# A change to a kernel

A Trainium2 kernel in Tile. Each change is traced through the code before it is run; then its result is given, and at the end why.

## The inputs

From the reference program:

~~~python
D_MODEL = 1024
BATCH = 1
SEQ = 256
DEPTH = 1
N_MIXERS = 2
D_FF = 4 * D_MODEL
EPS = 1e-6
GLA_HEADS = 4
GLA_DK = D_MODEL // 2
GLA_DV = D_MODEL
GLA_HEAD_K = GLA_DK // GLA_HEADS
GLA_HEAD_V = GLA_DV // GLA_HEADS
GLA_GATE_RANK = 16
GLA_GATE_NORM = 16.0
GLA_CHUNK = 64
GLA_IN = 2 * GLA_DK + 2 * GLA_DV + GLA_GATE_RANK
FOX_HEADS = 16
FOX_HEAD_DIM = D_MODEL // FOX_HEADS
FOX_BLOCK = 128
FOX_IN = 3 * D_MODEL + FOX_HEADS + D_MODEL
DEPTH_2 = 2
GRID_W = 64
CTX_LEN = 256
N_MIXERS_2 = 4
HEAD_DIM = 64
ROPE_THETA = 10000.0
NA_HEADS = 16
NA_WIN_H = 8
NA_WIN_W = 16
GQA_HEADS = 16
GQA_KV_HEADS = 4
SWA_HEADS = 16
SWA_KV_HEADS = 2
SWA_WINDOW = 128
Q_BLOCK = 128
LRU_WIDTH = D_MODEL
LRU_BLOCKS = 16
LRU_BLOCK_DIM = LRU_WIDTH // LRU_BLOCKS
CONV_WIDTH = 4
LRU_C = 8.0
FFN_HIDDEN = ((8 * D_MODEL + 2) // 3 + 255) // 256 * 256
N_MOD = 6
MASK_VALUE = -1e30
N_NA_LAYERS = (DEPTH_2 + 3) // N_MIXERS_2
N_GQA_LAYERS = (DEPTH_2 + 2) // N_MIXERS_2
def setup_inputs(seed=0):
    out = dict(first_inputs(seed))
    for name, value in second_inputs(seed + 1).items():
        if name != "x":
            out[name + "_2"] = value
    return out
def setup_inputs(seed=0):
    import zlib
    import numpy as np
    out = dict(_drawn_inputs(seed))
    spreads = {}
    factors = {'norm_mix_2': 8.0,
     'norm_ffn_2': 6.633,
     'norm_final_2': 2.713,
     'na_rpb_2': 8.0,
     'gqa_q_gain_2': 8.0,
     'gqa_k_gain_2': 8.0}
    for name, (base, spread) in spreads.items():
        noise = np.random.default_rng([zlib.crc32(name.encode()), seed]).standard_normal(out[name].shape)
        drawn = base * np.exp(spread * noise) if base else spread * noise
        out[name] = __import__('jax').numpy.asarray(drawn.astype(out[name].dtype))
    for name, factor in factors.items():
        out[name] = (out[name] * factor).astype(out[name].dtype)
    return out
~~~

## The kernel

This version passes the check below. Parts that the changes do not touch are left out, as marked.

~~~python
from contextlib import ExitStack
import numpy as np
import concourse.bass as bass
import concourse.tile as tile
from concourse import mybir
from concourse._compat import with_exitstack
F32 = mybir.dt.float32
F32R = mybir.dt.float32r
BF16 = mybir.dt.bfloat16
U8 = mybir.dt.uint8
AF = mybir.ActivationFunctionType
ALU = mybir.AluOpType
AX = mybir.AxisListType
P = 128
D = 1024
KD = D // P
S = 256
N2 = 2 * S
NT = S // P
EPS = 1e-6
NEG = -3.0e38
NF = 4096 // P
FH = 2816
NFT = FH // P
HALF = NFT // 2
LEVELS = (1, 2, 4, 8, 16, 32, 64)
C_IDENT, C_TRI, C_COS, C_SIN, C_END = 0, 128, 256, 384, 512
# ... lines 28 to 61 left out
UNITS = _units()
SLOT = {s: i for i, s in enumerate(dict.fromkeys(UNITS))}
@with_exitstack
def net(ctx, tc, x, xt, vecs, gk_w, gk_up, gk_b, g_onorm, wst, final_norm, ctx_in, ctx_t, ada, ada_b, cvec,
        norm_final, rpb, q_gain, k_gain, cmat, cmask, out):
    nc = tc.nc
    V, A, G, T = nc.vector, nc.scalar, nc.gpsimd, nc.tensor
    sb = ctx.enter_context(tc.tile_pool(name="sb", bufs=1))
    ps = ctx.enter_context(tc.tile_pool(name="ps", bufs=1, space=bass.MemoryType.PSUM))
    dr = ctx.enter_context(tc.tile_pool(name="dr", bufs=1, space=bass.MemoryType.DRAM))
    ctr = [0]
    def nm(s):
        ctr[0] += 1
        return f"{s}_{ctr[0]}"
    NT2 = 58
    NW = 12
    def t2(shape, dt=F32):
        return sb.tile([P] + shape, dt, tag="t", bufs=NT2, name=nm("t"))
    def p4(shape, dt=F32):
        return sb.tile([P] + shape, dt, tag="w", bufs=NW, name=nm("p"))
    def col(n=8):
        return sb.tile([P, n], F32, tag="c", bufs=40, name=nm("c"))
    def bank(dt=F32):
        return ps.tile([P, 512], dt, tag="bank", bufs=8, name=nm("b"))
    def const(shape, name, dt=F32):
        return sb.tile(shape, dt, name=name)
# ... lines 88 to 99 left out
    def bcast_row(dst, src, lo, n):
        nc.sync.dma_start(out=dst, in_=bass.AP(tensor=src.tensor, offset=src.offset + lo, ap=[[0, P], [1, n]]))
    raws, convs = {}, {}
    wpos = [0, 0, 0]
    cap = [3]
    def w_load(upto):
        while wpos[0] < min(upto, len(UNITS)):
            raw = sb.tile([P, 1024], F32, tag="raw", bufs=5, name=nm("raw"))
            nc.sync.dma_start(out=raw, in_=wst[SLOT[UNITS[wpos[0]]]])
            raws[wpos[0]] = raw
            wpos[0] += 1
    def w_split(upto):
        while wpos[1] < min(upto, len(UNITS)):
            i = wpos[1]
            raw = raws.pop(i)
            n = 512 if UNITS[i][0] == "h" and UNITS[i][1] == "ffn_out0" and (UNITS[i][2] % HALF) == HALF - 1 else 1024
            h = sb.tile([P, 1024], F32R, tag="w", bufs=NW, name=nm("wh"))
            l = sb.tile([P, 1024], F32R, tag="w", bufs=NW, name=nm("wl"))
            A.copy(out=h[:, :n], in_=raw[:, :n])
            V.tensor_tensor(out=l[:, :n], in0=raw[:, :n], in1=h[:, :n], op=ALU.subtract)
            convs[i] = (h, l)
            wpos[1] += 1
    def wnext(kind):
        i = wpos[2]
        assert UNITS[i][:len(kind)] == kind, (UNITS[i], kind)
        wpos[2] += 1
        w_load(max(i + 1, wpos[1]) + 4)
        w_split(i + 1)
        while wpos[1] < len(UNITS) and wpos[1] - wpos[2] + 1 < cap[0]:
            w_load(wpos[1] + 4)
            w_split(wpos[1] + 1)
        return convs.pop(i)
    def mm3(o, lh, ll, rh, rl, first, last):
        T.matmul(o, lhsT=lh, rhs=rh, start=first, stop=False)
        T.matmul(o, lhsT=ll, rhs=rh, start=False, stop=False)
        T.matmul(o, lhsT=lh, rhs=rl, start=False, stop=last)
    def inv_root(o, ms, n, eps=EPS):
        G.tensor_scalar(out=ms, in0=ms, scalar1=eps, scalar2=None, op0=ALU.add)
        G.tensor_tensor(out=o, in0=ms, in1=mhalf[:, 0:n], op=ALU.pow)
    def root_of(ms):
        V.scalar_tensor_tensor(out=ms[:, 2:3], in0=ms[:, 0:1], scalar=EPS, in1=ms[:, 1:2], op0=ALU.add, op1=ALU.add)
        G.tensor_tensor(out=ms[:, 3:4], in0=ms[:, 2:3], in1=mhalf[:, 0:1], op=ALU.pow)
        return ms[:, 3:4]
    def rstd_of(halves):
        junk = [t2([512]), t2([512])]
        ms = col()
        for hf in range(2):
            A.activation(out=junk[hf], in_=halves[hf], func=AF.Square, scale=1.0 / 32.0,
                         accum_out=ms[:, hf:hf + 1])
        return root_of(ms), junk
    def normed(halves):
        r, xn = rstd_of(halves)
        for hf in range(2):
            V.tensor_scalar(out=xn[hf], in0=halves[hf], scalar1=r, scalar2=None, op0=ALU.mult)
        return xn
    def to_T(*args):
        for _ in to_T_steps(*args):
            pass
    def to_T_steps(xns, dst, t0, scale=None, bias=None):
        n = P * len(xns)
        for k in range(KD):
            pt = bank()
            for i, xn in enumerate(xns):
                T.transpose(out=pt[:, i * P:(i + 1) * P], in_=xn[k // 4][:, (k % 4) * P:(k % 4 + 1) * P],
                            identity=ident)
            h, l = dst[k][0][:, t0:t0 + n], dst[k][1][:, t0:t0 + n]
            if scale is None:
                A.copy(out=h, in_=pt[:, :n])
                V.tensor_tensor(out=l, in0=pt[:, :n], in1=h, op=ALU.subtract)
            elif bias is None:
                A.activation(out=h, in_=pt[:, :n], func=AF.Copy, scale=scale[:, k:k + 1])
                V.scalar_tensor_tensor(out=l, in0=pt[:, :n], scalar=scale[:, k:k + 1], in1=h,
                                       op0=ALU.mult, op1=ALU.subtract)
            else:
                r = t2([n])
                if k % 2:
                    A.activation(out=r, in_=pt[:, :n], func=AF.Identity, scale=scale[:, k:k + 1],
                                 bias=bias[:, k:k + 1])
                else:
                    V.tensor_scalar(out=r, in0=pt[:, :n], scalar1=scale[:, k:k + 1], scalar2=bias[:, k:k + 1],
                                    op0=ALU.mult, op1=ALU.add)
                A.copy(out=h, in_=r)
                V.tensor_tensor(out=l, in0=r, in1=h, op=ALU.subtract)
            yield
    def new_T(n=KD):
        ts_ = [t2([2, S], F32R) for _ in range(n)]
        return [(z[:, 0, :], z[:, 1, :]) for z in ts_]
    def new_T2():
        return [(t2([N2], F32R), t2([N2], F32R)) for _ in range(KD)]
    def xs(X, k, t0, n):
        return X[k][0][:, t0:t0 + n], X[k][1][:, t0:t0 + n]
    def mm_f(o, u, X, k, t0, n, first, last):
        h, l = u
        mm3(o, h[:, k * P:(k + 1) * P], l[:, k * P:(k + 1) * P], *xs(X, k, t0, n), first, last)
    def mm_r(acs, u, xp, t, first, last):
        h, l = u
        for hf in range(2):
            c = slice(hf * 512, (hf + 1) * 512)
            mm3(acs[hf], xp[0][:, t * P:(t + 1) * P], xp[1][:, t * P:(t + 1) * P], h[:, c], l[:, c], first, last)
    def mm_h(o, u, j, xp, t, first, last):
        h, l = u
        c = slice(j * 512, (j + 1) * 512)
        mm3(o, xp[0][:, t * P:(t + 1) * P], xp[1][:, t * P:(t + 1) * P], h[:, c], l[:, c], first, last)
# ... lines 203 to 205 left out
    def mod(L, ci, v):
        assert (L, v) in ready
        return modc[(L, ci, v)]
    site = [0]
    def ada_jobs(jobs):
        steps = [(L, v, both, k) for L, v, both in jobs for k in range(KD)]
        loaded = {}
        def load(n):
            if n < len(steps):
                L, v, _, k = steps[n]
                loaded[n] = sb.tile([P, D], F32, tag="ada", bufs=2, name=nm("a"))
                nc.sync.dma_start(out=loaded[n], in_=ada[(L * 6 + v) * KD + k])
        later = []
        def advance():
            for z in list(later):
                if z[0] < site[0]:
                    z[0] = site[0]
                    if next(z[1], "end") == "end":
                        later.remove(z)
# ... lines 225 to 243 left out
    def ada_finish(L, v, n_c):
# ... lines 245 to 251 left out
        if v in (2, 5):
            yield
            for ci in range(n_c):
                grows[(L, ci, v)] = dr.tile([D], F32, name=nm("row"))
# ... lines 256 to 260 left out
    def load_gates(L, v):
        for ci in range(2):
            for half in range(2):
                if (L, ci, v) in grows:
                    gates[(L, ci, v, half)] = t2([512])
                    bcast_row(gates[(L, ci, v, half)], grows[(L, ci, v)], 512 * half, 512)
    def run(gen, n=1):
        for _ in range(n):
            next(gen, None)
    def ada_run(gen, n=1):
        site[0] += 1
        for _ in range(n):
            f = next(gen, None)
        if f is not None:
            f()
# ... lines 276 to 278 left out
    gkT, gkup, gkbias = t2([S]), t2([512]), t2([512])
    in_order = tc.manual_schedule(engines={mybir.EngineType.SP, mybir.EngineType.Activation, mybir.EngineType.DVE})
    in_order.__enter__()
    for n in range(KD // 2):
        nc.sync.dma_start(out=xraw[n], in_=xt[:, 2 * n:2 * n + 2, :])
# ... lines 284 to 287 left out
        for hf in range(2):
# ... lines 289 to 310 left out
    def later_operands():
        for n in range(2):
            mf = t2([4, P])
            m = min(4, len(LEVELS) - 4 * n)
            nc.sync.dma_start(out=mf[:, 0:m, :], in_=cmask[:, 4 * n:4 * n + m, :])
            G.tensor_copy(out=masks[:, 4 * n:4 * n + m, :], in_=mf[:, 0:m, :])
        bcast_row(gon, g_onorm, 0, 256)
    def conditioning():
        nc.sync.dma_start(out=bcol, in_=ada_b)
        for ci in range(2):
            bcast_row(crow[ci], cvec, ci * D, D)
    rx = [col() for _ in range(NT)]
    def norm_factors():
        for t in range(NT):
            r, _ = rstd_of(xin[t])
            G.tensor_copy(out=rx[t][:, 0:1], in_=r)
            G.tensor_tensor(out=rx[t][:, 1:2], in0=r, in1=r, op=ALU.mult)
            G.tensor_scalar(out=rx[t][:, 2:3], in0=r, scalar1=1.0 / 16.0, scalar2=None, op0=ALU.mult)
    qT, kT, bT = [[t2([2, S]) for _ in range(2)] for _ in range(3)]
    las, zs, es = [], [t2([512]) for _ in range(NT)], [t2([512]) for _ in range(NT)]
    def decay_sums(t):
        pb = bank()
        for h in range(4):
            T.matmul(pb[:, h * P:(h + 1) * P], lhsT=las[t][:, h * P:(h + 1) * P], rhs=tri, start=True, stop=True)
        for h in range(2):
            A.copy(out=bT[h][:, :, t * P:(t + 1) * P],
                   in_=pb[:, h * S:(h + 1) * S].rearrange("p (h t) -> p h t", h=2))
    for f in range(8):
# ... lines 339 to 370 left out
        if f == 5:
            later_operands()
            cap[0] = 5
        if f == 7:
            decay_sums(0)
    in_order.__exit__(None, None, None)
    in_order = tc.manual_schedule(engines={mybir.EngineType.Activation})
    in_order.__enter__()
    AT = [t2([4, P]) for _ in range(NT)]
    ATc = t2([4, P])
    ident4 = ident.rearrange("p (o t) -> p o t", o=1).to_broadcast([P, 4, P])
    def level_diag():
        yield
        for t in range(NT):
            pd = bank()
            sl = slice(t * P, (t + 1) * P)
            for h in range(4):
                T.matmul(pd[:, h * P:(h + 1) * P], lhsT=kT[h // 2][:, h % 2, sl], rhs=qT[h // 2][:, h % 2, sl],
                         start=True, stop=True)
            V.tensor_tensor(out=AT[t], in0=pd.rearrange("p (h t) -> p h t", h=4), in1=ident4, op=ALU.mult)
    def level(li):
# ... lines 392 to 408 left out
        for t in range(NT):
            pl = bank()
            for h in range(4):
                o = (h % 2) * S + t * P
                X = xf[h // 2][1][:, o:o + P]
# ... lines 414 to 435 left out
    def core_step():
        if open_:
            run(open_.pop(0))
        if core:
            open_.append(core.pop(0))
            run(open_[-1])
    vtok = []
    ac = [[bank() for _ in range(2)] for _ in range(NT)]
    for k in range(KD):
        u = wnext(("r", "w_in", k))
        for t in range(NT):
            mm_r(ac[t], u, xT[k], t, k == 0, k == KD - 1)
        if k == 0:
            decay_sums(1)
        if k == 2:
            conditioning()
        if k == 5:
            cap[0] = 3
        core_step()
    for t in range(NT):
        d = [t2([512]) for _ in range(2)]
        for hf in range(2):
# ... lines 458 to 463 left out
    def gate_half(hf, between):
        ac = [bank() for _ in range(NT)]
        for kp in range(4):
            u = wnext(("h", "w_in", 2 * kp, 2048 + 512 * hf))
            for j in range(2):
                k = 2 * kp + j
                for t in range(NT):
                    mm_h(ac[t], u, j, xT[k], t, k == 0, k == KD - 1)
            between(kp)
        for t in range(NT):
# ... lines 474 to 481 left out
        for hf in range(2):
# ... lines 483 to 494 left out
    def gated_heads(t, hf):
        for h in (2 * hf, 2 * hf + 1):
            vs = slice((h % 2) * 256, (h % 2 + 1) * 256)
            V.scalar_tensor_tensor(out=ys[t][hf][:, vs], in0=ost[t][hf][:, vs], scalar=sums[t][1][:, h:h + 1],
                                   in1=sg[t][hf][:, vs], op0=ALU.mult, op1=ALU.mult)
    yT = new_T()
    def heads_T(ks):
        for k in ks:
            pt = bank()
            for t in range(NT):
                T.transpose(out=pt[:, t * P:(t + 1) * P], in_=ys[t][k // 4][:, (k % 4) * P:(k % 4 + 1) * P],
                            identity=ident)
            h, l = yT[k]
            A.copy(out=h, in_=pt[:, :S])
            V.tensor_tensor(out=l, in0=pt[:, :S], in1=h, op=ALU.subtract)
# ... lines 510 to 514 left out
    def second(kp):
        if kp == 0:
            for t in range(NT):
                heads_out(t)
            for t in range(NT):
                gated_heads(t, 0)
        if kp == 2:
            heads_T(range(4))
        if kp in (1, 3):
            ada_run(adaA)
    gate_half(1, second)
    in_order.__exit__(None, None, None)
    def residual(res, ac):
        for hf in range(2):
            V.tensor_tensor(out=res[hf], in0=ac[hf], in1=res[hf], op=ALU.add)
    ac = [[bank() for _ in range(2)] for _ in range(NT)]
    late = []
    for k in range(KD):
# ... lines 533 to 536 left out
        if k < KD - 5:
            for t in range(NT):
                mm_r(ac[t], u, yT[k], t, k == 0, False)
        else:
            late.append((k, u))
    heads_T(range(4, KD))
    hT = new_T()
    for t in range(NT):
        for k, u in late:
            if (t, k) == (1, KD - 1):
                to_T([xin[0]], hT, 0, vc[:, V_FFN0, :])
            mm_r(ac[t], u, yT[k], t, False, k == KD - 1)
        residual(xin[t], ac[t])
    late.clear()
    def tok_up(src, us, finish):
        for t in range(NT):
            o = bank()
            for kp in range(4):
                if t == 0:
                    if kp == 3:
                        to_T([xn[1]], src, P, *finish[1:])
                    us.append(wnext(finish[0]))
                for j in range(2):
                    mm_h(o, us[kp], j, src[2 * kp + j], t, kp + j == 0, kp + j == 4)
            yield t, o
    def tok_T(r, t, zs):
        pt = bank()
        for i in range(len(zs)):
            T.transpose(out=pt[:, i * P:(i + 1) * P], in_=r[:, i * P:(i + 1) * P], identity=ident)
        for i, z in enumerate(zs):
            h, l = [y[:, t * P:(t + 1) * P] for y in z]
            A.copy(out=h, in_=pt[:, i * P:(i + 1) * P])
            V.tensor_tensor(out=l, in0=pt[:, i * P:(i + 1) * P], in1=h, op=ALU.subtract)
# ... lines 570 to 572 left out
    for t, o in tok_up(hT, us, (("h", "ff1"), vc[:, V_FFN0, :])):
# ... lines 574 to 576 left out
        toks.append(r)
    us.clear()
    ac = [[bank() for _ in range(2)] for _ in range(NT)]
    for t in range(NT):
        r, _ = rstd_of(xin[t])
        rr.append(col())
        G.tensor_tensor(out=rr[t][:, 0:1], in0=r, in1=r, op=ALU.mult)
    def ctx_tiles():
        ts_ = []
        for t in range(NT):
            c = [t2([512]) for _ in range(2)]
            for hf in range(2):
                nc.sync.dma_start(out=c[hf], in_=ctx_in[t * P:(t + 1) * P, hf * 512:(hf + 1) * 512])
            ts_.append(c)
        return ts_
# ... lines 592 to 614 left out
    def up1():
        u = wnext(("f", "ff1"))
        pu = bank()
        for k in range(KD):
            mm_f(pu[:, :S], u, hT, k, 0, S, k == 0, k == KD - 1)
        r = t2([S])
        A.activation(out=r, in_=pu[:, :S], func=AF.Relu)
        A.activation(out=r, in_=r, func=AF.Square)
        z = t2([2, S], F32R)
        A.copy(out=z[:, 0, :], in_=r)
        V.tensor_tensor(out=z[:, 1, :], in0=r, in1=z[:, 0, :], op=ALU.subtract)
        return z[:, 0, :], z[:, 1, :]
# ... lines 627 to 631 left out
    def na_bias(head):
        if head < 16:
            biases[head] = t2([NT, S])
            nc.sync.dma_start(out=biases[head], in_=rpb[head])
    for f in range(NF):
# ... lines 637 to 640 left out
        for t in range(NT):
            mm_r(ac[t], u, cur, t, f == 0, f == NF - 1)
        if f < 20:
            ada_run(adaA) if f % 4 != 3 else None
        elif f < 28:
            run(adaA, 8)
            ada_run(adaB) if f % 4 != 3 else None
        if f == 16:
# ... lines 649 to 651 left out
        elif f == 20:
            aT = new_T2()
            ctx_T = ctx_parts(rc, mod(0, 1, 1), mod(0, 1, 0))
            run(ctx_T)
        elif f > 20:
            run(ctx_T)
    na_bias(0)
    na_bias(1)
# ... lines 660 to 662 left out
    for hf in range(2):
        bcast_row(fnb[hf], final_norm, 512 * hf, 512)
    for t in range(NT):
        for hf in range(2):
            V.scalar_tensor_tensor(out=lat[t][hf], in0=ac[t][hf], scalar=rr[t][:, 0:1], in1=lat[t][hf],
                                   op0=ALU.mult, op1=ALU.add)
        r, _ = rstd_of(lat[t])
        for hf in range(2):
# ... lines 671 to 674 left out
    def v_half(hf, tiles, units=None, between=None):
        ac = {t: bank() for t in tiles}
        for kp in range(4):
# ... lines 678 to 682 left out
            for j in range(2):
                k = 2 * kp + j
                for t in tiles:
                    mm_h(ac[t], u, j, aT[k], t, k == 0, k == KD - 1)
            if tiles[0] == 0 or hf == 0 and kp < 3:
                ada_run(adaB)
# ... lines 689 to 807 left out
    def staged(units, fill, done):
        live, after = [], []
        for n in range(len(units) + 8):
            if after and next(after[0], "end") == "end":
                after.pop(0)
                if after:
                    next(after[0], None)
            if n < len(units):
                g = units[n]()
                next(g, None)
                live.append((n, g))
            fill(n)
            keep = []
            for m, g in sorted(live, key=lambda z: -z[0]):
                if m == n or next(g, "end") != "end":
                    keep.append((m, g))
                else:
                    after += done(m)
            live = keep
        assert not live
        for g in after:
            run(g, 9)
    for _ in na_proj(0):
        pass
    order = [(pr, e, kind) for pr in range(KD) for e in range(2) for kind in (2, 0, 1)]
    oc_acc = {}
    def oproj_ctx():
        ac = [bank() for _ in range(2)]
        oc_acc[0] = ac
        for kp in range(4):
            u = wnext(("h", "na_o", 2 * kp, 0))
            for j in range(2):
                k = 2 * kp + j
                while oT[k] is None:
                    yield
                for t in range(2):
                    mm_h(ac[t], u, j, oT[k], 2 + t, k == 0, k == KD - 1)
                    yield
    def chain():
        for pr in range(1, KD):
            yield from na_proj(pr)
        yield from oproj_ctx()
    steps = chain()
    run(steps, 5)
    def fill(n):
        if n < len(order):
            run(steps, (n + 1) * 16 // 6 - n * 16 // 6 if n < 40 else 2)
        if n % 6 == 0:
            ada_run(adaB, 100 if n == 36 else 1)
        if n == 42:
            load_gates(0, 2)
    def done(m):
        pr, r = divmod(m, 6)
        return [na_pv(pr)] if r == 5 else []
    staged([lambda z=z: na_unit(*z) for z in order], fill, done)
    def gated(res, acs, L, ci, v, hf):
        tmp = t2([512])
        V.tensor_tensor(out=tmp, in0=acs, in1=gates[(L, ci, v, hf)], op=ALU.mult)
        V.tensor_tensor(out=res[hf], in0=tmp, in1=res[hf], op=ALU.add)
    hc = ctx_tiles()
    run(steps, 100)
    for t in range(2):
        gated(hc[t], oc_acc[0][t], 0, 1, 2, 0)
    def o_half(hf, t0, res, ci, between=None):
        ac = [bank() for _ in range(2)]
        for kp in range(4):
            if kp == 2 and between is not None:
                between()
            u = wnext(("h", "na_o", 2 * kp, 512 * hf))
            for j in range(2):
                k = 2 * kp + j
                for t in range(2):
                    mm_h(ac[t], u, j, oT[k], t0 + t, k == 0, k == KD - 1)
        for t in range(2):
            gated(res[t], ac[t], 0, ci, 2, hf)
# ... lines 883 to 888 left out
    def ffn_act(pa, pg_, n):
        a = t2([n])
        A.activation(out=a, in_=pa[:, :n], func=AF.Silu)
        V.tensor_tensor(out=a, in0=pg_[:, :n], in1=a, op=ALU.mult)
        if n > S:
            h, l = t2([n], F32R), t2([n], F32R)
        else:
            z = t2([2, n], F32R)
            h, l = z[:, 0, :], z[:, 1, :]
        A.copy(out=h, in_=a)
        V.tensor_tensor(out=l, in0=a, in1=h, op=ALU.subtract)
        return h, l
    def ffn_up(L, src, n):
        ps_ = []
        for _ in range(2):
            u = wnext(("f", f"ffn_in{L}"))
            o = bank()
            for k in range(KD):
                mm_f(o[:, :n], u, src, k, 0, n, k == 0, k == KD - 1)
            ps_.append(o)
        return ffn_act(*ps_, n)
    def ffn_up_first(src):
        us, os_ = [], []
        for _ in range(4):
            us.append(wnext(("f", "ffn_in0")))
            os_.append(bank())
            for k in range(KD):
                mm_f(os_[-1][:, S:N2], us[-1], src, k, S, S, k == 0, k == KD - 1)
        to_T(xn, src, 0, mod(0, 0, 4), mod(0, 0, 3))
        z = []
        for n in range(4):
            for k in range(KD):
                mm_f(os_[n][:, 0:S], us[n], src, k, 0, S, k == 0, k == KD - 1)
            if n % 2:
                z.append(ffn_act(*os_[n - 1:n + 1], N2))
        return z
    def ffn_down0(hf, uu, tiles, between=None):
        ac = {t: bank() for t in tiles}
        for f2 in range(0, HALF, 2):
            u = wnext(("h", "ffn_out0"))
            for j in range(min(2, HALF - f2)):
                f = f2 + j
                for t in tiles:
                    mm_h(ac[t], u, j, uu[f], t, f == 0, f == HALF - 1)
            ada_run(adaC)
            if f2 == 4 and between is not None:
                between()
        for t in tiles:
            gated((lat + hc)[t], ac[t], 0, t // 2, 5, hf)
    gq, gkk = const([P, 64], "gq"), const([P, 64], "gkk")
    bcast_row(gq, q_gain, 0, 64)
    bcast_row(gkk, k_gain, 0, 64)
    cs = t2([2 * P])
    nc.sync.dma_start(out=cs, in_=cmat[:, C_COS:])
    tabs = {}
    for name, g in (("q", gq), ("k", gkk)):
        for t in range(NT):
            cg, sg_ = const([P, 64], f"cg{name}{t}"), const([P, 64], f"sg{name}{t}")
            cos = cs[:, 64 * t:64 * t + 64]
            sin = cs[:, P + 64 * t:P + 64 * t + 64]
            G.tensor_tensor(out=cg, in0=cos, in1=g, op=ALU.mult)
            sv, gv, dv = [z.rearrange("p (a b c) -> p a b c", a=2, b=2) for z in (sin, g, sg_)]
            for b in range(2):
                G.tensor_tensor(out=dv[:, :, b, :], in0=sv[:, :, b, :], in1=gv[:, :, 1 - b, :], op=ALU.mult)
            tabs[(name, t)] = (cg, sg_)
    for part in range(2):
        uu = []
        for f in range(HALF):
            if part == 0 and f < 2:
                uu += ffn_up_first(fT) if f == 0 else []
            else:
                uu.append(ffn_up(0, fT, N2))
            ada_run(adaC, 2)
        if part == 0:
            load_gates(0, 5)
            for hf in range(2):
                ffn_down0(hf, uu, (2, 3, 0, 1))
        else:
            for hf in range(2):
                ffn_down0(hf, uu, (2, 3))
            xn = [normed(t) for t in hc]
            ffn_down0(0, uu, (0, 1))
            bT2 = new_T2()
            ada_run(adaC, 100)
            cap[0] = 7
            ffn_down0(1, uu, (0, 1), lambda: to_T(xn, bT2, S, mod(1, 1, 1), mod(1, 1, 0)))
            xn = [normed(t) for t in lat]
    def bc_h(tab, nh):
        return tab.rearrange("p (o d) -> p o d", o=1).to_broadcast([P, nh, 64])
    def roped(y, nh, tab):
        cg, sg_ = tab
        a, b = t2([nh, 64]), t2([nh, 64])
        V.tensor_tensor(out=a, in0=y, in1=bc_h(cg, nh), op=ALU.mult)
        yield
        yv, bv = [z.rearrange("p h (a b c) -> p h a b c", a=2, b=2) for z in (y, b)]
        sv = sg_.rearrange("p (o a b c) -> p o a b c", o=1, a=2, b=2)
        for bb in range(2):
            V.tensor_tensor(out=bv[:, :, :, bb, :], in0=yv[:, :, :, 1 - bb, :],
                            in1=sv[:, :, :, bb, :].to_broadcast([P, nh, 2, 16]), op=ALU.mult)
        yield
        V.tensor_tensor(out=a, in0=a, in1=b, op=ALU.add)
        return a
    kHs = [t2([N2], F32R) for _ in range(4)]
    kLs = [t2([N2], F32R) for _ in range(4)]
    vg = [None] * 4
    kv_units = []
    def kv_steps(ac):
        for kp in range(4):
            if 2 in ac:
                kv_units.append(wnext(("h", "gqa_qkv", 2 * kp, D)))
                u = kv_units[-1]
            else:
                u = kv_units.pop(0)
            for j in range(2):
                k = 2 * kp + j
                for t in ac:
                    mm_h(ac[t], u, j, bT2[k], t, k == 0, k == KD - 1)
                    yield
    def kv_pass(tiles):
        ac = {t: bank() for t in tiles}
        for _ in kv_steps(ac):
            pass
        return ac
    def heads(src, n):
        return src[:, 0:64 * n].rearrange("p (h d) -> p h d", d=64)
    def kv_finish(ac, t):
        sq = t2([4, 64])
        ms, rs = col(), col()
        A.activation(out=sq, in_=heads(ac[t], 4), func=AF.Square, scale=0.125)
        vg[t] = t2([256])
        A.copy(out=vg[t], in_=ac[t][:, 256:512])
        yield
        V.tensor_reduce(out=ms[:, :4], in_=sq, axis=AX.X, op=ALU.add)
        inv_root(rs[:, :4], ms[:, :4], 4)
        if t >= 2:
            y = t2([4, 64])
            V.tensor_tensor(out=y, in0=heads(ac[t], 4), in1=bc_h(gkk, 4), op=ALU.mult)
        else:
            y = yield from roped(heads(ac[t], 4), 4, tabs[("k", t)])
        yield
        V.tensor_tensor(out=y, in0=y, in1=rs[:, :4].rearrange("p (h o) -> p h o", o=1).to_broadcast([P, 4, 64]),
                        op=ALU.mult)
        kd, ke = t2([4, 2, 64], F32R), t2([4, 2, 64], F32R)
        for u in range(2):
            A.copy(out=kd[:, :, u, :], in_=y)
        yield
        V.tensor_tensor(out=ke[:, :, 0, :], in0=y, in1=kd[:, :, 0, :], op=ALU.subtract)
        A.copy(out=ke[:, :, 1, :], in_=ke[:, :, 0, :])
        yield
        yield
        kv_T(t, (kd, ke))
    def kv_T(t, kde):
        pos = ((t + 2) % 4) * P
        for src, dst in zip(kde, (kHs, kLs)):
            pt = bank(F32R)
            for h in range(4):
                T.transpose(out=pt[:, h * P:(h + 1) * P], in_=src[:, h, :, :].rearrange("p u d -> p (u d)"),
                            identity=identr)
            for h in range(4):
                if dst is kHs:
                    A.copy(out=dst[h][:, pos:pos + P], in_=pt[:, h * P:(h + 1) * P])
                else:
                    V.tensor_copy(out=dst[h][:, pos:pos + P], in_=pt[:, h * P:(h + 1) * P])
    def q_proj(hf, ac):
        for kp in range(4):
            u = wnext(("h", "gqa_qkv", 2 * kp, 512 * hf))
            for j in range(2):
                k = 2 * kp + j
                for t in range(2):
                    mm_h(ac[t], u, j, bT2[k], t, k == 0, k == KD - 1)
                    yield
    q1_units = []
    def q_proj1(ac, t):
        for kp in range(4):
            if t == 0:
                q1_units.append(wnext(("h", "gqa_qkv", 2 * kp, 512)))
            for j in range(2):
                k = 2 * kp + j
                mm_h(ac[t], q1_units[kp], j, bT2[k], t, k == 0, k == KD - 1)
                yield
    qst, qf = {}, {}
    def q_finish(hf, ac, t):
        sq = t2([8, 64])
        ms, rs = col(), col()
        qf[(hf, t)] = rs
        A.activation(out=sq, in_=heads(ac[t], 8), func=AF.Square)
        yield
        V.tensor_reduce(out=ms, in_=sq, axis=AX.X, op=ALU.add)
        inv_root(rs, ms, 8, 64 * EPS)
        yield
        y = yield from roped(heads(ac[t], 8), 8, tabs[("q", t)])
        yield
        qds = []
        for j in range(2):
            qd = t2([4, 2, 64], F32R)
            A.copy(out=qd[:, :, 0, :], in_=y[:, 4 * j:4 * j + 4, :])
            qds.append(qd)
        yield
        for j, qd in enumerate(qds):
            V.tensor_tensor(out=qd[:, :, 1, :], in0=y[:, 4 * j:4 * j + 4, :], in1=qd[:, :, 0, :], op=ALU.subtract)
        yield
        yield
        for j, qd in enumerate(qds):
            pt = bank(F32R)
            for h in range(4):
                T.transpose(out=pt[:, h * P:(h + 1) * P], in_=qd[:, h, :, :].rearrange("p u d -> p (u d)"),
                            identity=identr)
            yield
            z = t2([4, P], F32R)
            A.copy(out=z, in_=pt.rearrange("p (h t) -> p h t", h=4))
            qst[(2 * hf + j, t)] = z
    def alternate(gens):
        while gens:
            for g in list(gens):
                if next(g, "end") == "end":
                    gens.remove(g)
                yield
    def beside(front, back):
        for _ in front:
            next(back, None)
    cap[0] = 3
    load_gates(1, 2)
    acx = kv_pass((2, 3))
    to_T(xn, bT2, 0, mod(1, 0, 1), mod(1, 0, 0))
    back = alternate([kv_finish(acx, t) for t in (2, 3)])
    aq = [bank(), bank()]
    beside(q_proj(0, aq), back)
    run(back, 100)
    aq0 = [aq[0], t2([512])]
    A.copy(out=aq0[1], in_=aq[1])
    back = alternate([q_finish(0, aq0, t) for t in range(2)])
    acl = {t: bank() for t in (0, 1)}
    beside(kv_steps(acl), back)
    run(back, 100)
    back = alternate([kv_finish(acl, t) for t in range(2)])
    aq = [bank(), bank()]
    def gqa_chain():
        yield from q_proj1(aq, 0)
        yield from alternate([q_proj1(aq, 1), q_finish(1, aq, 0)])
        q1_units.clear()
        yield from q_finish(1, aq, 1)
        for t, k in [(0, k) for k in range(KD)] + [(1, k) for k in range(KD // 2)]:
            if k == 0:
                oacc.append([bank() for _ in range(2)])
            while (k, t) not in og_done:
                yield
            u = wnext(("r", "gqa_o", k))
            if k >= KD // 2:
                held.append((k, u))
            mm_r(oacc[t], u, og[k], t, k == 0, k == KD - 1)
            if t == 1:
                run(out0)
            yield
        run(out0, 9)
        yield
        yield from to_T_steps([xn[0]], eT, 0, mod(1, 0, 4), mod(1, 0, 3))
    def attn_out(t):
        for hf in range(2):
            gated(lat[t], oacc[t][hf], 1, 0, 2, hf)
            yield
        r, y = rstd_of(lat[t])
        yield
        for hf in range(2):
            V.tensor_scalar(out=y[hf], in0=lat[t][hf], scalar1=r, scalar2=None, op0=ALU.mult)
        xn.append(y)
    oacc, og_done, held = [], set(), []
    out0 = attn_out(0)
    eT = new_T()
    chain_ = gqa_chain()
    for _ in range(11):
        run(chain_)
        run(back, 2)
    run(back, 100)
    og = [None] * KD
    def gqa_unit(head, t):
        kvh = head // 4
        sl = bank()
        q = qst[(kvh, t)][:, head % 4, :]
        T.matmul(sl, lhsT=q, rhs=kHs[kvh], start=True, stop=False)
        T.matmul(sl, lhsT=q, rhs=kLs[kvh], start=False, stop=True)
        yield
        mx = col()
        pl = t2([N2])
        r = qf[(head // 8, t)][:, head % 8:head % 8 + 1]
        V.tensor_reduce(out=mx[:, 0:1], in_=sl, axis=AX.X, op=ALU.max, negate=True)
        G.tensor_tensor(out=mx[:, 1:2], in0=mx[:, 0:1], in1=r, op=ALU.mult)
        yield
        A.activation(out=pl, in_=sl, func=AF.Exp, scale=r, bias=mx[:, 1:2], accum_out=mx[:, 2:3])
        yield
        V.reciprocal(out=mx[:, 3:4], in_=mx[:, 2:3])
        if t == 0 and head % 4 == 1:
            A.activation(out=pl, in_=pl, func=AF.Copy, scale=mx[:, 3:4])
        else:
            V.tensor_scalar(out=pl, in0=pl, scalar1=mx[:, 3:4], scalar2=None, op0=ALU.mult)
        yield
        pt = bank()
        for c in range(4):
            T.transpose(out=pt[:, c * P:(c + 1) * P], in_=pl[:, c * P:(c + 1) * P], identity=ident)
        yield
        probs[head] = t2([4, P])
        A.copy(out=probs[head], in_=pt.rearrange("p (c q) -> p c q", c=4))
    def gqa_pv(hp, t):
        po = bank()
        kvh = hp // 2
        for c in range(4):
            for e in range(2):
                T.matmul(po[e * 64:(e + 1) * 64, 0:P], lhsT=vg[(c + 2) % 4][:, kvh * 64:(kvh + 1) * 64],
                         rhs=probs[2 * hp + e][:, c, :], start=(c == 0), stop=(c == 3))
        del probs[2 * hp], probs[2 * hp + 1]
        yield
        if t == 0:
            z = t2([2, S], F32R)
            og[hp] = (z[:, 0, :], z[:, 1, :])
        o = [z[:, t * P:(t + 1) * P] for z in og[hp]]
        A.copy(out=o[0], in_=po[:, 0:P])
        V.tensor_tensor(out=o[1], in0=po[:, 0:P], in1=o[0], op=ALU.subtract)
        og_done.add((hp, t))
    gorder = [(h, t) for t in range(2) for h in range(16)]
    def qfill(n):
        run(chain_, 3 if n < 16 else 1)
    def qdone(m):
        head, t = gorder[m]
        return [gqa_pv(head // 2, t)] if head % 2 else []
    xn = []
    staged([lambda z=z: gqa_unit(*z) for z in gorder], qfill, qdone)
    run(chain_, 200)
    for ks in (held[:-1], held[-1:]):
        for hf in range(2):
            c = slice(hf * 512, (hf + 1) * 512)
            for k, (h, l) in ks:
                mm3(oacc[1][hf], og[k][0][:, P:S], og[k][1][:, P:S], h[:, c], l[:, c], False, k == KD - 1)
            if k == KD - 1:
                gated(lat[1], oacc[1][hf], 1, 0, 2, hf)
    xn.append(normed(lat[1]))
    load_gates(1, 5)
    nfb = [t2([512]) for _ in range(2)]
    for hf in range(2):
        bcast_row(nfb[hf], norm_final, 512 * hf, 512)
    ups = new_T(2)
    toks = []
    for t, o in tok_up(eT, us, (("g", "ffn_in1"), mod(1, 0, 4), mod(1, 0, 3))):
        r = t2([S])
        A.activation(out=r, in_=o[:, 0:S], func=AF.Silu)
        V.tensor_tensor(out=r, in0=o[:, S:N2], in1=r, op=ALU.mult)
        toks.append(r)
    us.clear()
    tok_T(toks[0], 0, ups)
    up2 = ffn_up(1, eT, S)
    tok_T(toks[1], 1, ups)
    ups.append(up2)
    ac = [[bank() for _ in range(2)] for _ in range(NT)]
    last = []
    for f in range(NFT):
        cur = ups.pop(0)
        if 3 <= f + 2 < NFT:
            ups.append(ffn_up(1, eT, S))
        u = wnext(("r", "ffn_out1", f))
        if f < NFT - 3:
            mm_r(ac[0], u, cur, 0, f == 0, False)
            for hf in range(2):
                mm_h(ac[1][hf], u, hf, cur, 1, f == 0, hf == 1 and f == NFT - 4)
        else:
            last.append((f, u, cur))
    def out_rows(t, lo, n, y):
        nc.sync.dma_start(out=out[t * P:(t + 1) * P, lo:lo + n], in_=y)
    def finish_cols(o, t, hf, lo, n, ms):
        c, g = slice(lo, lo + n), gates[(1, 0, 5, hf)][:, lo:lo + n]
        tmp, y = t2([n]), t2([n])
        V.tensor_tensor(out=tmp, in0=o, in1=g, op=ALU.mult)
        V.tensor_tensor(out=tmp, in0=tmp, in1=lat[t][hf][:, c], op=ALU.add)
        A.activation(out=y, in_=tmp, func=AF.Square, scale=1.0 / 32.0, accum_out=ms)
        z = t2([n])
        V.tensor_tensor(out=z, in0=tmp, in1=nfb[hf][:, c], op=ALU.mult)
        return z
    def last_mms(o, t, c0, n, first):
        for f, (h, l), xp in last:
            mm3(o, xp[0][:, t * P:(t + 1) * P], xp[1][:, t * P:(t + 1) * P], h[:, c0:c0 + n], l[:, c0:c0 + n],
                first and f == NFT - 3, f == NFT - 1)
    ms, zs_ = col(), []
    for hf in range(2):
        last_mms(ac[0][hf], 0, 512 * hf, 512, False)
        zs_.append(finish_cols(ac[0][hf], 0, hf, 0, 512, ms[:, hf:hf + 1]))
    r = root_of(ms)
    for hf in range(2):
        A.activation(out=zs_[hf], in_=zs_[hf], func=AF.Copy, scale=r)
        out_rows(0, 512 * hf, 512, zs_[hf])
    ms, zs_ = col(), []
    for n, (hf, lo, w) in enumerate(((0, 0, 512), (1, 0, 256), (1, 256, 256))):
        o = bank()[:, 0:w] if n else ac[1][0]
        last_mms(o, 1, 512 * hf + lo, w, n > 0)
        if n == 0:
            gated(lat[1], ac[1][1], 1, 0, 5, 1)
        zs_.append(finish_cols(o, 1, hf, lo, w, ms[:, n:n + 1]))
        if n == 1:
            V.scalar_tensor_tensor(out=ms[:, 3:4], in0=ms[:, 0:1], scalar=EPS, in1=ms[:, 1:2], op0=ALU.add, op1=ALU.add)
    V.tensor_tensor(out=ms[:, 2:3], in0=ms[:, 2:3], in1=ms[:, 3:4], op=ALU.add)
    G.tensor_tensor(out=ms[:, 4:5], in0=ms[:, 2:3], in1=mhalf[:, 0:1], op=ALU.pow)
    r = ms[:, 4:5]
    V.tensor_scalar(out=zs_[0], in0=zs_[0], scalar1=r, scalar2=None, op0=ALU.mult)
    out_rows(1, 0, 512, zs_[0])
    for n in (1, 2):
        A.activation(out=zs_[n], in_=zs_[n], func=AF.Copy, scale=r)
        out_rows(1, 256 + 256 * n, 256, zs_[n])
def _constants():
    cm = np.zeros((P, C_END), np.float32)
    cm[:, C_IDENT:C_IDENT + P] = np.eye(P, dtype=np.float32)
    j, i = np.meshgrid(np.arange(P), np.arange(P), indexing="ij")
    cm[:, C_TRI:C_TRI + P] = np.where(j <= i, np.float32(1.0 / 16.0), np.float32(0.0))
    inv = np.float32(1.0) / (np.float32(10000.0) ** (np.arange(0, 32, 2, dtype=np.float32) / np.float32(32)))
    tok = np.arange(S)
    for t in range(NT):
        tt = tok[t * P:(t + 1) * P]
        for a, pos in enumerate((tt // 64, tt % 64)):
            ang = (pos.astype(np.float32)[:, None] * inv.astype(np.float32)).astype(np.float32)
            c, s = np.cos(ang), np.sin(ang)
            o = C_COS + 64 * t + 32 * a
            cm[:, o:o + 16] = c
            cm[:, o + 16:o + 32] = c
            o = C_SIN + 64 * t + 32 * a
            cm[:, o:o + 16] = -s
            cm[:, o + 16:o + 32] = s
    mk = np.zeros((P, len(LEVELS), P), np.float32)
    for n, s in enumerate(LEVELS):
        mk[:, n, :] = (j // (2 * s) == i // (2 * s)) & (j % (2 * s) < s) & (i % (2 * s) >= s)
    return cm, mk
def _biases(rpb):
    p = np.arange(P)
    kc = np.arange(64)
    qc = 63 - p % 64
    start = np.clip(qc - 8, 0, 48)
    inside = (kc[None, :] >= start[:, None]) & (kc[None, :] < start[:, None] + 16)
    dr = (2 * np.arange(NT)[None, :, None] + p[:, None, None] // 64 + 4) + np.arange(4)[None, None, :]
    dc = np.where(inside, p[:, None] % 64 - 48 + kc[None, :], 0)
    idx = dr[:, :, :, None] * 31 + dc[:, None, None, :]
    flat = rpb.reshape(rpb.shape[0], -1)
    b = np.where(inside[None, :, None, None, :], flat[:, np.clip(idx, 0, flat.shape[1] - 1)], np.float32(-1e30))
    return b.reshape(rpb.shape[0], P, NT, S)
def _stream(w):
    a = np.zeros((len(SLOT), P, 1024), np.float32)
    for s, i in SLOT.items():
        m = w[s[1]]
        if s[0] == "f":
            c = s[2]
            a[i].reshape(P, KD, P)[...] = m[:, c:c + P].reshape(KD, P, P).transpose(1, 0, 2)
        elif s[0] == "r":
            a[i] = m[s[2] * P:(s[2] + 1) * P, s[3]:s[3] + 1024]
        elif s[0] == "g":
            k = s[2]
            a[i].reshape(P, 2, 2, 256)[...] = m.reshape(-1, P, 2, FH)[k:k + 2, :, :, :256].transpose(1, 0, 2, 3)
        else:
            k, c = s[2], s[3]
            n = 1 if s[1] == "ffn_out0" and k % HALF == HALF - 1 else 2
            a[i].reshape(P, 2, 512)[:, :n] = m[k * P:(k + n) * P, c:c + 512].reshape(n, P, 512).transpose(1, 0, 2)
    return a
def kernel(**inputs):
    import concourse.bacc as _bacc
    from concourse.bass_utils import run_bass_kernel_spmd as _run
    f = {k: np.asarray(v) for k, v in inputs.items()}
    def cols(v):
        return v.reshape(KD, P).T
    def features(a):
        return a.T.reshape(KD, P, S).transpose(1, 0, 2)
    vecs = np.stack([cols(f["l0_norm_mix"]), cols(f["l0_norm_ffn"]), cols(f["norm_mix_2"][0]),
                     cols(f["norm_mix_2"][1]), cols(f["norm_ffn_2"][0]), cols(f["norm_ffn_2"][1])], axis=1)
    wst = _stream({
        "w_in": f["l0_w_in"], "w_out": f["l0_w_out"], "ff1": f["l0_w_ff1"], "ff2": f["l0_w_ff2"],
        "na_qkv": f["na_w_qkv_2"][0], "na_o": f["na_w_o_2"][0], "ffn_in0": f["ffn_w_in_2"][0],
        "ffn_out0": f["ffn_w_out_2"][0], "gqa_qkv": f["gqa_w_qkv_2"][0], "gqa_o": f["gqa_w_o_2"][0],
        "ffn_in1": f["ffn_w_in_2"][1], "ffn_out1": f["ffn_w_out_2"][1],
    })
    ada = f["ada_w_2"].reshape(2, D, 6, KD, P).transpose(0, 2, 3, 4, 1).reshape(96, P, D)
    ada_b = f["ada_b_2"].reshape(2, 6, KD, P).transpose(3, 0, 1, 2)
    cvec = np.stack([f["c_2"].reshape(-1), f["c_ctx_2"].reshape(-1)])
    gk_w = f["l0_w_in"][:, 3072:3088].reshape(KD, P, 16).transpose(1, 0, 2).reshape(P, KD * 16)
    cm, mk = _constants()
    ins = [
        ("x", f["x"][0]), ("xt", features(f["x"][0])), ("vecs", vecs), ("gk_w", gk_w),
        ("gk_up", f["l0_w_gk_up"]), ("gk_b", f["l0_b_gk"].reshape(-1)),
        ("g_onorm", f["l0_g_onorm"]), ("wst", wst), ("final_norm", f["final_norm"]), ("ctx", f["ctx_2"][0]),
        ("ctxt", features(f["ctx_2"][0])),
        ("ada", ada), ("ada_b", ada_b), ("cvec", cvec), ("norm_final", f["norm_final_2"]),
        ("rpb", _biases(f["na_rpb_2"][0])), ("q_gain", f["gqa_q_gain_2"][0]), ("k_gain", f["gqa_k_gain_2"][0]),
        ("cmat", cm), ("cmask", mk),
    ]
    nc = _bacc.Bacc("TRN2", target_bir_lowering=False, num_devices=1)
    arrays, args = {}, []
    for name, a in ins:
        a = np.ascontiguousarray(a)
        arrays[f"in_{name}_dram"] = a
        args.append(nc.dram_tensor(f"in_{name}_dram", a.shape, mybir.dt.from_np(a.dtype), kind="ExternalInput").ap())
    args.append(nc.dram_tensor("out_0_dram", (S, D), F32, kind="ExternalOutput").ap())
    with tile.TileContext(nc) as tc:
        net(tc, *args)
    r = _run(nc, [arrays], core_ids=[0])
    return r.results[0]["out_0_dram"].reshape(1, S, D)
~~~

## The check

Each version is built for the chip and then run in the instruction-level simulator with its race detector on. The run must end, and the outputs must be finite and agree with the reference within bounds. A version can fail by a data race, a semaphore race, a deadlock, NaN or inf, wrong values, a read of memory that it has not written, or a refusal by the build. The simulator fills memory that was never written with NaN and refuses most reads of bytes that still belong to an earlier tile. Tile gives a tile its slot at its first write; tiles of one tag take their slots in the order in which the code first writes them, while other ready work may be reordered; a deadlock over slots is found when the kernel is built.

## Change 1, to the kernel above

~~~diff
--- before.py
+++ after.py
@@ -1108,39 +1108,51 @@
             next(back, None)
     cap[0] = 3
     load_gates(1, 2)
+    in_order = tc.manual_schedule(engines={mybir.EngineType.PE, mybir.EngineType.Activation, mybir.EngineType.DVE})
+    in_order.__enter__()
     acx = kv_pass((2, 3))
     to_T(xn, bT2, 0, mod(1, 0, 1), mod(1, 0, 0))
     back = alternate([kv_finish(acx, t) for t in (2, 3)])
+    acl = {t: bank() for t in (0, 1)}
+    beside(kv_steps(acl), back)
+    run(back, 100)
+    back = alternate([kv_finish(acl, t) for t in range(2)])
     aq = [bank(), bank()]
     beside(q_proj(0, aq), back)
     run(back, 100)
     aq0 = [aq[0], t2([512])]
     A.copy(out=aq0[1], in_=aq[1])
-    back = alternate([q_finish(0, aq0, t) for t in range(2)])
-    acl = {t: bank() for t in (0, 1)}
-    beside(kv_steps(acl), back)
+    aq = [bank(), bank()]
+    back = q_finish(0, aq0, 0)
+    projs = [q_proj1(aq, t) for t in range(2)]
+    for n in range(10):
+        run(projs[n // 8])
+        if n < 9:
+            run(back)
     run(back, 100)
-    back = alternate([kv_finish(acl, t) for t in range(2)])
-    aq = [bank(), bank()]
-    def gqa_chain():
-        yield from q_proj1(aq, 0)
-        yield from alternate([q_proj1(aq, 1), q_finish(1, aq, 0)])
+    def finishes():
+        yield from q_finish(1, aq, 0)
+        yield from q_finish(0, aq0, 1)
+        run(projs[1], 9)
         q1_units.clear()
         yield from q_finish(1, aq, 1)
+    def oproj():
         for t, k in [(0, k) for k in range(KD)] + [(1, k) for k in range(KD // 2)]:
             if k == 0:
                 oacc.append([bank() for _ in range(2)])
             while (k, t) not in og_done:
                 yield
+            if k == KD - 2:
+                cap[0] = 2
             u = wnext(("r", "gqa_o", k))
             if k >= KD // 2:
                 held.append((k, u))
-            mm_r(oacc[t], u, og[k], t, k == 0, k == KD - 1)
-            if t == 1:
-                run(out0)
-            yield
+            for hf in range(2):
+                mm_h(oacc[t][hf], u, hf, og[k], t, k == 0, k == KD - 1)
+                if t == 1:
+                    run(out0)
+                yield
         run(out0, 9)
-        yield
         yield from to_T_steps([xn[0]], eT, 0, mod(1, 0, 4), mod(1, 0, 3))
     def attn_out(t):
         for hf in range(2):
@@ -1154,11 +1166,7 @@
     oacc, og_done, held = [], set(), []
     out0 = attn_out(0)
     eT = new_T()
-    chain_ = gqa_chain()
-    for _ in range(11):
-        run(chain_)
-        run(back, 2)
-    run(back, 100)
+    finish_, oproj_ = finishes(), oproj()
     og = [None] * KD
     def gqa_unit(head, t):
         kvh = head // 4
@@ -1202,16 +1210,20 @@
         o = [z[:, t * P:(t + 1) * P] for z in og[hp]]
         A.copy(out=o[0], in_=po[:, 0:P])
         V.tensor_tensor(out=o[1], in0=po[:, 0:P], in1=o[0], op=ALU.subtract)
+        yield
         og_done.add((hp, t))
     gorder = [(h, t) for t in range(2) for h in range(16)]
     def qfill(n):
-        run(chain_, 3 if n < 16 else 1)
+        if n < 6:
+            run(projs[1])
+        run(finish_, 2 if n < 16 else 1)
+        run(oproj_)
     def qdone(m):
         head, t = gorder[m]
         return [gqa_pv(head // 2, t)] if head % 2 else []
     xn = []
     staged([lambda z=z: gqa_unit(*z) for z in gorder], qfill, qdone)
-    run(chain_, 200)
+    run(oproj_, 200)
     for ks in (held[:-1], held[-1:]):
         for hf in range(2):
             c = slice(hf * 512, (hf + 1) * 512)
@@ -1220,6 +1232,8 @@
             if k == KD - 1:
                 gated(lat[1], oacc[1][hf], 1, 0, 2, hf)
     xn.append(normed(lat[1]))
+    in_order.__exit__(None, None, None)
+    cap[0] = 3
     load_gates(1, 5)
     nfb = [t2([512]) for _ in range(2)]
     for hf in range(2):
~~~

### Trace

1. The hunks in order.
 - Hunk 1a opens `tc.manual_schedule` on PE, Activation and DVE before `kv_pass((2, 3))`.
 - Hunk 1b moves `acl`/`kv_steps(acl)` ahead of `q_proj(0, aq)`. It touches tags "bank" (8), "w" (12), "t" (58), "c" (40).
 - Hunk 1c splits the query work: `q_finish(0, aq0, 0)` and ten steps of `projs` now; the rest goes to `finishes()` and `qfill`.
 - Hunk 1d: `oproj()` replaces the chain's tail with `mm_h` per half and a yield per half; `cap[0] = 2` at k = 6.
 - Hunk 2 removes the 11-step warm-up and makes `finish_`, `oproj_`.
 - Hunk 3 adds a yield before `og_done.add` and rewrites `qfill`.
 - Hunk 4 closes the schedule and sets `cap[0] = 3`.

2. Does the weight stream still match UNITS? `_units` is left out, so only the order of `wnext` calls can be compared. Before: D columns (4), 0 columns (4), 512 columns (4), then gqa_o 0..7 and 0..3. After: `kv_steps(acl)` has no 2 in `ac`, so it pops `kv_units`; then `q_proj(0)`, `q_proj1(aq, 0)` and `oproj` in the same order. `projs[1]` has t = 1 and calls no `wnext`. The sequence is identical.

3. Can "w" block the in-order engines? A unit takes two of 12 slots, so six units fit.
 - At entry, `cap[0] = 7` has left D0..D3, Q0, Q1 converted: six units. With cap 3 the D calls convert nothing more, since 5, 4, 3 and 2 ahead all fail `ahead + 1 < 3`.
 - D0..D3 are last read in `kv_steps(acl)`, now before `wnext` Q0 converts Q2. The order fits.
 - In `q_proj1`, R0..R3 stay held; at R3 two more (O0, O1) are converted, which makes six.
 - O2 is converted at fill 9; the R units are last read at fill 5 (step 4).
 - Held are O4..O7. At O6 the cap is 2, ahead is 1, and nothing is added. At O7 one unit is added: five. At the second O0, four held + current + one ahead = six. The same holds through the second O3 with the first ffn_in1 unit. No seventh unit is ever needed inside the section.

4. Are the Q tiles there before a unit names them? `q_finish` has ten yields: activation, reduce, two in `roped`, one after it, after the copies, two after the subtracts, one per transpose group. The loop gives eight steps to `projs[0]` (4 x 2, all of it), two to `projs[1]`, nine to `back`, and `run(back, 100)` finishes it. So `qst[(0,0)]`, `qst[(1,0)]` and `qf[(0,0)]` exist for heads 0..7.
 Fill n performs nexts 2n+1 and 2n+2 of `finish_`. Next 11 (fill 5) sets `qst[(3,0)]`; unit 8 is created after fill 7. Nexts 11..21 cover `q_finish(0, aq0, 1)`, and next 31 (fill 15) ends `q_finish(1, aq, 1)`. Unit 16, the first with t = 1, comes after fill 15.
 `projs[1]` gets six steps in fills 0..5, eight in all, so `aq[1]` is complete before next 21 (fill 10). Every dictionary lookup has its writer.

5. `aq` is rebound: does a generator take the wrong banks? `aq0` keeps old `aq[0]` and an SBUF copy of `aq[1]`, emitted before the rebinding. `finishes()` looks up `aq` late and finds the second pair, which nothing rebinds again.

6. Banks before `staged`: `acx` 2 + `acl` 2 + one `kv_T` transpose bank = 5; then `acl` 2 + `aq` 2 + 1 = 5; then old `aq[0]`, two new and one transpose = 4. `to_T` adds one beside `acx`. All fit in 8.

7. Banks in `staged`, where in-order PE could stall for ever. Iteration n runs the pv step, unit n's matmuls, the fill, then older units newest first. `sl` lives from iteration n to the Exp at n+2, and `pt` from n+4 to n+5. `po` is written at odd n from 7 on (7, 9, 11...) and read at n+1: the extra yield makes three nexts, and the pop immediately starts the following pv, so one pair per two iterations is sustained.
 - Fill 9: sl 9, 8, 7; pt of unit 4; po; `aq[1]`; the second transpose bank from next 20; then `oacc[0][0]` = 8. Next, sl 7 is read by Exp, and pt of unit 5 brings it back to 8; pt of unit 4 is then read.
 - Iteration 10: po is read, sl 10 makes 7; next 21 reads the transpose bank; `oacc[0][1]` makes 7.
 - Iteration 11: po is 7, sl 11 is 8; nexts 23 and 24 do the last reads of `aq[1]`.
 - Iteration 15: three score banks, one pt, po, two oacc, one query transpose = 8; next 31 in that fill frees it.
 - Fill 25: sl 3, pt 1, po 1, `oacc[0]` 2, `oacc[1][0]` = 8; `run(out0)` reads `oacc[0][0]` at once. Fill 26: 7 after `oacc[1][1]`, then `oacc[0][1]` is read.
 The count touches 8 and never asks for a ninth, so program order is itself a schedule that completes.

8. Does `oproj` keep pace and compute the same sum? `og_done` for (k, 0) comes at iteration 9+2k, so k = 0 takes fills 9 and 10 and k = 7 takes 23 and 24; (0, 1) is ready at 25 and (3, 1) at 31. `mm_h(oacc[t][hf], u, hf, ...)` uses `h[:, hf*512:...]`, the slice of `mm_r`, with the same first and last flags. t = 1 stops at k = 3 with last False; the held k = 4..7 then add with start False and stop at 7. Each half has its own bank, so interleaving cannot clear another group's bits; the Trainium skill's PSUM page confines a start matmul's clearing to its bank.

9. `to_T_steps([xn[0]], ...)` without the former yield: `out0` needs four nexts and gets eight in fills 25..32. `xn.append(y)` happens at fill 28 into the list emptied before `staged`. `xn[0]` exists at fill 33.

10. Tag "t" under in-order ACT and DVE. Early in staged: `lat` 4, gates 2, `bT2` 16, K tiles 8, `vg` 4, Q 2, `aq0[1]` 1 = 37, plus about 7 temporaries. `bT2` ends at fill 5. Late: `lat`, gates, K, `vg` 18, og 8, eT 8, Q 4, and about 10 in flight = 48. Tiles from the omitted parts cannot be totalled, but the visible margin below 58 is wide. "c" gains about three live `mx` and four `qf` columns, as in the earlier order.

11. Reads of `bT2` columns 0..255 by `kv_steps(acl)`: `to_T(xn, bT2, 0, ...)` is emitted before, and Tile tracks the read. The K tiles are filled for all four positions before the first unit: both `back` generators are run out with `run(back, 100)`. No operand moves to an engine that may not touch its memory; Pool still sees only SBUF columns.

12. Weighing: no fault found. The riskiest access is the first write of `oacc[0][0]` at fill 9 on a full PSUM under in-order PE. It closes because the eighth bank is free there and the next bank wanted follows `A.activation(out=pl, in_=sl, ...)` of unit 7. The remaining doubt is slots held by the omitted parts. The forecast is a pass.

Verdict before the run: it passes the check (chance of passing: 87 in 100).

### Result

The version passed the check. It also gave the right result on a Trainium2 chip.

## Why change 1 passed

A near version deadlocked:

~~~text
DeadlockException: Deadlock detected!
Tile raw_2231_10319 (needed by I-10320, InstDMACopy from kernel.py::108) is waiting for a slot of tag 'raw' of pool 'sb' (bufs=5); all of that tag's slots are held by raw_2152_10015, raw_2167_10073, raw_2182_10131, raw_2198_10190, raw_2214_10253.
Tile wh_2199_10192 (needed by I-10194, InstTensorCopy from kernel.py::118) is waiting for a slot of tag 'w' of pool 'sb' (bufs=12); all of that tag's slots are held by wh_2104_9829, wh_2123_9901, wh_2138_9959, wh_2153_10017, wh_2168_10075, wh_2183_10133, wl_2105_9830, wl_2124_9902, wl_2139_9960, wl_2154_10018, wl_2169_10076, wl_2184_10134.
[cut]
~~~

From that version to this one:

~~~diff
--- before.py
+++ after.py
@@ -1135,4 +1135,5 @@
         yield from q_finish(0, aq0, 1)
         run(projs[1], 9)
+        q1_units.clear()
         yield from q_finish(1, aq, 1)
     def oproj():
@@ -1142,4 +1143,6 @@
             while (k, t) not in og_done:
                 yield
+            if k == KD - 2:
+                cap[0] = 2
             u = wnext(("r", "gqa_o", k))
             if k >= KD // 2:
@@ -1231,4 +1234,5 @@
     xn.append(normed(lat[1]))
     in_order.__exit__(None, None, None)
+    cap[0] = 3
     load_gates(1, 5)
     nfb = [t2([512]) for _ in range(2)]
~~~

The tightest place is tag "w": 12 slots, two per unit, six units. In the second gqa_o round `held` keeps O4..O7 until after `staged`, which leaves two units. `cap[0] = 2` at `k == KD - 2` makes O6 convert nothing, O7 convert O0 again, and that O0 convert O1: four held, one current, one ahead, exactly six. Each later `wnext` converts one more only after the previous unit's second `mm_h` is written, so an older pair can be released.

The near version lacks that line. With the cap at 3, O7 already converts the second O1, and the second O0 asks for O2, a seventh unit. The message shows six `wh`/`wl` pairs holding "w" and `wh_2199_10192` waiting. It does not name the units; counting the conversions in the code, which the name spacing matches, makes them O4..O7, O0, O1.

Activation is in order and stops at `A.copy(out=h[:, :n], in_=raw[:, :n])`; DVE stops at the subtract. O0's second half is issued a fill later, behind PE work needing banks that only those engines free. The five raw slots then stay full, hence `raw_2231_10319`.

The deciding rule is from code and message: under the manual order, a slot must be freed by work that does not wait behind its request.

The trace in hindsight. Step 3 decided it: "At the second O0, four held + current + one ahead = six", which the near version's six holders bear out. One statement in it is false: "at R3 two more (O0, O1) are converted". R2 has only R3 ahead, so it converts O0; R3 converts O1 alone. The total of six stands.

Step 7's bank count recounts to 8, and step 12 ranks the PSUM place first although "w" is as tight. Step 2 rests on the left-out `_units`, and step 10's "visible margin below 58 is wide" is partly a guess, since omitted tiles are not counted. The build, the simulator and the chip run settle that the slots sufficed.

To carry over. When a change puts Activation, DVE and PE in program order around prefetched tiles, count held, current and ahead units against the tag's slots at each prefetch. Check too that a read freeing a slot is written before the request.
